# A change to a kernel

A Trainium2 kernel in Tile. Each change is traced through the code before it is run; then its result is given, and at the end why.

## The inputs

From the reference program:

~~~python
D_MODEL = 1024
BATCH = 1
SEQ = 128
DEPTH = 2
DEC_BATCH = 1
DEC_SEQ = 512
PAST_LEN = 256
GRID_W = 64
N_HEADS = 16
HEAD_DIM = D_MODEL // N_HEADS
ATTN_SCALE = HEAD_DIM ** -0.5
WIN_ROWS = 8
WIN_COLS = 16
Q_BLOCK = 128
D_LRU = D_MODEL
LRU_BLOCKS = 8
LRU_BLOCK_W = D_LRU // LRU_BLOCKS
CONV_W = 4
LRU_C = 8.0
D_FF = -(-(8 * D_MODEL) // (3 * 256)) * 256
N_MOD = 6
N_ATTN = (DEPTH + 1) // 2
N_LRU = DEPTH // 2
RMS_EPS = 1e-6
NEG_INF = -1e30
kernel_name = 'hybrid_na_rglru_flow_step'
_drawn_inputs = setup_inputs
def setup_inputs(seed: int = 0) -> dict:
    key = jax.random.key(seed)
    ks = jax.random.split(key, 32)
    f32 = jnp.float32
    def nrm(k, shape, scale):
        return jax.random.normal(k, shape, f32) * scale
    D = D_MODEL
    u = jax.random.uniform(ks[20], (N_LRU, 2, D_LRU), f32, 0.9, 0.999)
    a0 = u ** (1.0 / LRU_C)
    return {
        'x_prompt': nrm(ks[0], (BATCH, SEQ, D), 1.0),
        'x_sample': nrm(ks[1], (DEC_BATCH, DEC_SEQ, D), 1.0),
        'c': nrm(ks[2], (DEC_BATCH, D), 1.0),
        'cache_k': nrm(ks[3], (DEC_BATCH, N_ATTN, PAST_LEN, N_HEADS, HEAD_DIM), 1.0),
        'cache_v': nrm(ks[4], (DEC_BATCH, N_ATTN, PAST_LEN, N_HEADS, HEAD_DIM), 1.0),
        'state_h': nrm(ks[5], (DEC_BATCH, N_LRU, 2, D_LRU), 0.5),
        'c_ctx': nrm(ks[6], (D,), 1.0),
        'norm_g': 1.0 + nrm(ks[7], (DEPTH, 2, D), 0.02),
        'w_mod': nrm(ks[8], (DEPTH, D, N_MOD * D), 0.5 * D ** -0.5),
        'b_mod': nrm(ks[9], (DEPTH, N_MOD * D), 0.02),
        'attn_w_qkv': nrm(ks[10], (N_ATTN, D, 3 * D), D ** -0.5),
        'attn_w_o': nrm(ks[11], (N_ATTN, D, D), D ** -0.5),
        'attn_rpb': nrm(ks[12], (N_ATTN, N_HEADS, 2 * WIN_ROWS - 1, 2 * WIN_COLS - 1), 0.1),
        'lru_w_in': nrm(ks[13], (N_LRU, D, 2 * D_LRU), D ** -0.5),
        'lru_conv_w': nrm(ks[14], (N_LRU, CONV_W, D_LRU), CONV_W ** -0.5),
        'lru_conv_b': nrm(ks[15], (N_LRU, D_LRU), 0.02),
        'lru_w_a': nrm(ks[16], (N_LRU, 2, LRU_BLOCKS, LRU_BLOCK_W, LRU_BLOCK_W), LRU_BLOCK_W ** -0.5),
        'lru_b_a': nrm(ks[17], (N_LRU, 2, D_LRU), 0.02),
        'lru_w_i': nrm(ks[18], (N_LRU, 2, LRU_BLOCKS, LRU_BLOCK_W, LRU_BLOCK_W), LRU_BLOCK_W ** -0.5),
        'lru_b_i': nrm(ks[19], (N_LRU, 2, D_LRU), 0.02),
        'lru_lam': jnp.log(a0) - jnp.log1p(-a0),
        'lru_w_out': nrm(ks[21], (N_LRU, D_LRU, D), D_LRU ** -0.5),
        'ffn_w_gu': nrm(ks[22], (DEPTH, D, 2 * D_FF), D ** -0.5),
        'ffn_w_down': nrm(ks[23], (DEPTH, D_FF, D), D_FF ** -0.5),
        'final_g': 1.0 + nrm(ks[24], (D,), 0.02),
    }
def setup_inputs(seed=0):
    import zlib
    import numpy as np
    out = dict(_drawn_inputs(seed))
    spreads = {}
    factors = {'norm_g': 3.054,
     'attn_rpb': 8.0,
     'lru_b_a': 22.344,
     'lru_b_i': 7.759,
     'final_g': 7.905,
     'cache_k': 8.0,
     'cache_v': 8.0}
    for name, (base, spread) in spreads.items():
        noise = np.random.default_rng([zlib.crc32(name.encode()), seed]).standard_normal(out[name].shape)
        drawn = base * np.exp(spread * noise) if base else spread * noise
        out[name] = __import__('jax').numpy.asarray(drawn.astype(out[name].dtype))
    for name, factor in factors.items():
        out[name] = (out[name] * factor).astype(out[name].dtype)
    return out
~~~

## The kernel

This version passes the check below.

~~~python
from contextlib import ExitStack, contextmanager
import numpy as np
import concourse.bass as bass
import concourse.tile as tile
from concourse import mybir
from concourse.masks import make_identity
F32 = mybir.dt.float32
F32R = mybir.dt.float32r
AF = mybir.ActivationFunctionType
ALU = mybir.AluOpType
AX = mybir.AxisListType
P = 128
D = 1024
KT = D // P
NLAT = 512
NTOK = 640
NT = NTOK // P
CHUNKS = ((0, 256), (256, 640))
EVEN = ((0, 320), (320, 640))
ROWS = 8
NH = 16
HD = 64
FF = 2816
NF = FF // P
PAST = 256
EPS = 1e-6
NEG = -1e30
QW = 512
VW = 256
LW = 643
NLT = 9
C0 = 515
NSW = 6
DVEB = (0, 1)
XO = ((0, 1), (2,), (3,), (4,))
COLS = ["ng00", "ng01", "ng10", "ng11", "cw0", "cw1", "cw2", "cw3", "cb",
        "ba0", "ba1", "bi0", "bi1", "lam0", "lam1", "h0", "h1", "bsh", "bsc"]
CI = {n: i for i, n in enumerate(COLS)}
def _lay(inp):
    g = {k: np.asarray(v) for k, v in inp.items()}
    def colmajor(v):
        return v.reshape(KT, P).T
    ng, cw = g["norm_g"], g["lru_conv_w"][0]
    vecs = [ng[0, 0], ng[0, 1], ng[1, 0], ng[1, 1], cw[0], cw[1], cw[2], cw[3], g["lru_conv_b"][0],
            g["lru_b_a"][0, 0], g["lru_b_a"][0, 1], g["lru_b_i"][0, 0], g["lru_b_i"][0, 1],
            g["lru_lam"][0, 0], g["lru_lam"][0, 1], g["state_h"][0, 0, 0], g["state_h"][0, 0, 1],
            g["b_mod"][0, :D], g["b_mod"][0, D:2 * D]]
    cols = np.concatenate([colmajor(v) for v in vecs], axis=1)
    rpb = g["attn_rpb"][0]
    def toeplitz(lo, hi, fill):
        e = np.full((NH, ROWS, 47, ROWS), fill, np.float32)
        for r in range(ROWS):
            e[:, r, lo + 23:hi + 24, :] = rpb[:, 7 - r:15 - r, lo + 15:hi + 16].transpose(0, 2, 1)
        return e
    mask = np.zeros((P, 2, 32), np.float32)
    for i, c0 in enumerate((0, 48)):
        for cl in range(16):
            c = c0 + cl
            st = min(max(c - 8, 0), 48)
            for j in range(32):
                k = c0 - 8 + j
                if not st <= k < st + 16:
                    mask[(15 - cl) * 8:(16 - cl) * 8, i, j] = NEG
    arr = {
        "xp": g["x_prompt"].reshape(P, D),
        "xs": g["x_sample"].reshape(NLAT, D),
        "cc": np.stack([g["c"].reshape(KT, P), g["c_ctx"].reshape(KT, P)]).reshape(2 * KT, P),
        "ck": g["cache_k"].reshape(PAST, D),
        "cv": g["cache_v"].reshape(PAST, D),
        "wm": g["w_mod"],
        "bm": g["b_mod"],
        "wqkv": g["attn_w_qkv"][0],
        "wo": g["attn_w_o"][0],
        "wi": g["lru_w_in"][0],
        "wa": g["lru_w_a"][0],
        "wx": g["lru_w_i"][0],
        "wlo": g["lru_w_out"][0],
        "gu": g["ffn_w_gu"],
        "dn": g["ffn_w_down"],
        "fg": g["final_g"].reshape(1, D),
        "cols": cols,
        "etoe": toeplitz(-15, 15, 0.0),
        "emid": toeplitz(-8, 7, NEG),
        "mask": mask.reshape(P, 64),
    }
    return {k: np.ascontiguousarray(v) for k, v in arr.items()}
OUTS = {"yp": (P, D), "ys": (NLAT, D), "nk": (P, D), "nv": (P, D), "nh": (2 * KT, P)}
class _Step:
    def __init__(self, ctx, nc, tc, i, o):
        self.ctx, self.nc, self.tc, self.i, self.o = ctx, nc, tc, i, o
        self.main = ctx.enter_context(tc.tile_pool(name="main", bufs=1))
        self.psum = ctx.enter_context(tc.tile_pool(name="psg", bufs=3, space=bass.MemoryType.PSUM))
        self.n, self.ng, self.nu = 0, 0, 0
        self.pbufs = {}
    def nm(self, s):
        self.n += 1
        return f"{s}_{self.n}"
    def t(self, shape, dt, tag, bufs=1, pool=None):
        return (pool or self.main).tile(shape, dt, tag=tag, name=self.nm(tag), bufs=bufs)
    def ps(self, tag=None):
        tag = tag if tag in self.ptags else self.ptags[0]
        return self.pp.tile([P, 512], F32, tag=tag, name=self.nm(tag), bufs=self.pbufs[tag])
    def pg(self, mx=True):
        self.ng += 1
        if mx and "mx" in self.pbufs and self.ng % 5 in (1, 3):
            return self.ps("mx")
        return self.psum.tile([P, 512], F32, tag="mm", name=self.nm("mm"), bufs=3)
    @contextmanager
    def phase(self, name, **tags):
        with self.tc.tile_pool(name="ps" + name, bufs=1, space=bass.MemoryType.PSUM) as self.pp, \
                self.tc.tile_pool(name=name, bufs=1) as self.sb:
            self.wx, self.quota, self.dve_hi = [tags.pop(t, 0) for t in ("wx", "quota", "dve_hi")]
            self.ptags, self.pbufs = list(tags), tags
            yield self.sb
    def big(self, dt=F32R):
        return self.t([P, KT, NTOK], dt, "big", 4)
    def unit(self, src, a, b):
        nc = self.nc
        raw = self.t([P, a, b], F32, "raw", 3)
        nc.sync.dma_start(raw, src)
        self.nu += 1
        if self.wx and self.nu % 3 == 0:
            hi = self.t([P, a, b], F32R, "whx", self.wx, self.sb)
            lo = self.t([P, a, b], F32R, "wlx", self.wx, self.sb)
        else:
            hi = self.t([P, a, b], F32R, "whi", 4)
            lo = self.t([P, a, b], F32R, "wlo", 4)
        if self.dve_hi:
            nc.vector.tensor_copy(hi, raw)
        else:
            nc.scalar.copy(hi, raw)
        nc.vector.tensor_tensor(lo, raw, hi.bitcast(F32), ALU.subtract)
        return hi, lo
    def ws(self, w, c0, xhi, xlo, evac, fill=1, chunks=CHUNKS):
        nc = self.nc
        hi, lo = self.unit(w[:, c0:c0 + P].rearrange("(k p) n -> p k n", p=P), KT, P)
        self.fill(fill)
        for t0, t1 in chunks:
            ps = self.pg()[:, :t1 - t0]
            s = slice(t0, t1)
            for k in range(KT):
                nc.tensor.matmul(ps, hi[:, k], xhi[:, k, s], start=(k == 0), stop=False)
                nc.tensor.matmul(ps, hi[:, k], xlo[:, k, s], start=False, stop=False)
                nc.tensor.matmul(ps, lo[:, k], xhi[:, k, s], start=False, stop=(k == KT - 1))
            evac(t0, s, ps)
    def ast(self, w, r0, nk, c0, qw, xhi, xlo, evac):
        nc = self.nc
        us = []
        for k0 in range(0, nk, D // qw):
            kn = min(D // qw, nk - k0)
            u = self.unit(w[r0 + k0 * P:r0 + (k0 + kn) * P, c0:c0 + qw].rearrange("(k p) n -> p k n", p=P), kn, qw)
            us += [(u[0][:, j], u[1][:, j]) for j in range(kn)]
        for tk in range(NT):
            ps = self.pg(c0 > 0)
            s = slice(tk * P, tk * P + P)
            for k in range(nk):
                hi, lo = us[k]
                nc.tensor.matmul(ps[:, :qw], xhi[:, k, s], hi, start=(k == 0), stop=False)
                nc.tensor.matmul(ps[:, :qw], xhi[:, k, s], lo, start=False, stop=False)
                nc.tensor.matmul(ps[:, :qw], xlo[:, k, s], hi, start=False, stop=(k == nk - 1))
            evac(tk, ps[:, :qw])
    def mod_half(self, l, c0):
        nc = self.nc
        acc = self.t([P, 2, 512], F32, "macc", 1)
        nc.gpsimd.memset(acc, 0.0)
        for s in range(2):
            nc.sync.dma_start(acc[0:1, s, :], self.i["bm"][l:l + 1, c0:c0 + 512])
        for k in range(KT):
            w = self.t([P, 512], F32, "mraw", 3)
            nc.sync.dma_start(w, self.i["wm"][l, k * P:(k + 1) * P, c0:c0 + 512])
            for s in range(2):
                nc.vector.scalar_tensor_tensor(acc[:, s], w, self.cs[:, s * KT + k:s * KT + k + 1], acc[:, s], ALU.mult, ALU.add)
            yield
        self.acc = acc
    def mod_cols(self, l, j0, out):
        for h in range(2):
            yield from self.mod_half(l, j0 * D + h * 512)
            for s in range(2):
                self.cols_of(self.acc[:, s], out[:, s, h * 4:h * 4 + 4])
    def mod_ss(self, l, j0, nsub):
        B = self.t([P, 2, KT], F32, f"B{l}{nsub}", 1)
        yield from self.mod_cols(l, j0, B)
        A = self.t([P, 2, KT], F32, f"A{l}{nsub}", 1)
        yield from self.mod_cols(l, j0 + 1, A)
        self.fin_A(A, l, nsub)
        self.AB[l, nsub] = (A, B)
    def mod_gate(self, l, j):
        G = self.t([P, 2, KT], F32, f"G{l}{j}", 1)
        yield from self.mod_cols(l, j, G)
        self.gcols[l, j] = G
    def gate(self, key):
        nc = self.nc
        G = self.need(self.gcols, key)
        ps = self.ps()
        nc.tensor.transpose(ps[:2 * KT, :P], G.rearrange("p s k -> p (s k)"), self.ident)
        row = self.t([2 * KT, P], F32, "grow", 1)
        nc.vector.tensor_copy(row, ps[:2 * KT, :P])
        gd = self.dram.tile([2 * KT, P], F32, tag="gd", name=self.nm("gd"), bufs=2)
        nc.sync.dma_start(gd, row)
        g = self.t([P, 2, D], F32, "gate", 1)
        nc.sync.dma_start(g, gd.rearrange("(o a) b -> o (a b)", o=1).broadcast_to([P, 2 * D]))
        return g
    def modulations(self):
        yield from self.mod_gate(0, 2)
        yield from self.mod_ss(0, 3, 1)
        yield from self.mod_gate(0, 5)
        yield from self.mod_ss(1, 0, 0)
        yield from self.mod_ss(1, 3, 1)
        yield from self.mod_gate(1, 2)
        yield from self.mod_gate(1, 5)
    def fill(self, n):
        for _ in range(min(n, self.quota)):
            self.quota -= 1
            next(self.mods, None)
    def need(self, d, key):
        while key not in d:
            next(self.mods)
        return d[key]
    def fin_A(self, A, l, nsub):
        g = self.col(f"ng{l}{nsub}")
        for s in range(2):
            self.nc.vector.scalar_tensor_tensor(A[:, s], A[:, s], 1.0, g, ALU.add, ALU.mult)
    def col(self, n, f=None):
        c = CI[n] * KT
        return self.cols[:, c:c + KT] if f is None else self.cols[:, c + f:c + f + 1]
    def start(self, xT, hi, lo, sp):
        nc = self.nc
        csv = self.cs.rearrange("p (s k) -> p k s", s=2)
        b1 = self.t([P, KT], F32, "b1", 1)
        nc.vector.tensor_scalar(b1, self.col("bsc"), 1.0, None, ALU.add)
        big = self.big(F32).rearrange("p k t -> p (k t)")
        free = [big[:, j * D:j * D + D] for j in range(5)]
        gt = self.t([P, 2, D], F32, "gate", 1)
        free += [gt[:, 0], gt[:, 1]]
        def tile_x(tk):
            self.tok_dma(nc.sync, tk, self.x[tk], self.i["xs"], self.i["xp"], True)
            xh, r = self.rstd(tk)
            nc.scalar.activation(xh, self.x[tk], AF.Identity, scale=r)
            for h in range(2):
                ps = self.ps()
                for j in range(4):
                    k = h * 4 + j
                    nc.tensor.transpose(ps[:, j * P:j * P + P], xh[:, k * P:k * P + P], self.ident)
                nc.scalar.copy(xT[:, h * 4:h * 4 + 4, tk * P:tk * P + P], ps.rearrange("p (j t) -> p j t", j=4))
        for blk in range(4):
            dve = blk in DVEB
            if dve:
                acc = self.t([P, 2, 256], F32, "sacc", 2, sp)
                nc.gpsimd.memset(acc, 0.0)
            pm = self.ps("sc")
            pn = None if dve else self.ps("sh")
            for h in range(2):
                for j in range(2):
                    if blk == 0:
                        for tk in XO[2 * h + j]:
                            tile_x(tk)
                    w = (free.pop() if free else self.t([P, D], F32, "sw", NSW, sp)).rearrange("p (k n) -> p k n", k=4)
                    c0 = j * D + blk * 256
                    nc.sync.dma_start(w, self.i["wm"][0, h * 512:h * 512 + 512, c0:c0 + 256].rearrange("(k p) n -> p k n", p=P))
                    for k4 in range(4):
                        kk = 4 * h + k4
                        if j or not dve:
                            m = pm if j else pn
                            nc.tensor.matmul(m[:2, 0:256], csv[:, kk], w[:, k4], start=(kk == 0), stop=(kk == KT - 1))
                        else:
                            for s in range(2):
                                nc.vector.scalar_tensor_tensor(acc[:, s], w[:, k4], csv[:, kk, s:s + 1], acc[:, s], ALU.mult, ALU.add)
            row = self.t([2, 512], F32, "srow", 2, sp)
            nc.scalar.copy(row[:, 0:256], pm[:2, 0:256])
            if not dve:
                nc.vector.tensor_copy(row[:, 256:512], pn[:2, 0:256])
            pt = self.ps()
            for q in range(2 if dve else 4):
                nc.tensor.transpose(pt[:, 2 * q:2 * q + 2], row[:, q * P:q * P + P], self.ident[:2, :2])
            Bt = pt[:, 4:8].rearrange("p (k s) -> p s k", s=2)
            if dve:
                pb = self.ps()
                for q in range(4):
                    nc.tensor.transpose(pb[:, q * P:q * P + P], acc[:, q // 2, (q % 2) * P:(q % 2) * P + P], self.ident)
                Bt = self.t([P, 2, 2], F32, "b0", 2)
                nc.vector.tensor_reduce(Bt, pb.rearrange("p (s k q) -> p s k q", s=2, k=2), AX.X, ALU.add)
            for kb in range(2):
                k = 2 * blk + kb
                A = self.t([P, 2], F32, "a0", 2)
                B = self.t([P, 2], F32, "b00", 2)
                nc.vector.tensor_scalar(A, pt[:, 2 * kb:2 * kb + 2], b1[:, k:k + 1], self.col("ng00", k), ALU.add, ALU.mult)
                nc.vector.tensor_scalar(B, Bt[:, :, kb], self.col("bsh", k), None, ALU.add)
                for s, sl in ((0, slice(0, NLAT)), (1, slice(NLAT, NTOK))):
                    v = xT[:, k, sl]
                    if k % 2:
                        nc.scalar.activation(v, v, AF.Identity, scale=A[:, s:s + 1], bias=B[:, s:s + 1])
                    else:
                        nc.vector.tensor_scalar(v, v, A[:, s:s + 1], B[:, s:s + 1], ALU.mult, ALU.add)
                self.split(hi[:, k], lo[:, k], xT[:, k])
    def cols_of(self, acc, out):
        ps = self.ps()
        for j in range(4):
            self.nc.tensor.transpose(ps[:, j * P:j * P + P], acc[:, j * P:j * P + P], self.ident)
        self.nc.vector.tensor_reduce(out, ps.rearrange("p (j q) -> p j q", j=4), AX.X, ALU.add)
    def rstd(self, tk):
        nc = self.nc
        xh = self.t([P, D], F32, "xhat", 2, self.sb)
        ss = self.t([P, 1], F32, "ss", 2)
        nc.scalar.activation(xh, self.x[tk], AF.Square, accum_out=ss)
        v = self.t([P, 1], F32, "var", 2)
        nc.vector.tensor_scalar(v, ss, 1.0 / D, EPS, ALU.mult, ALU.add)
        r = self.t([P, 1], F32, "rs", 2)
        nc.gpsimd.tensor_tensor(r, v, self.mhalf, ALU.pow)
        return xh, r
    def norm_head(self, tk):
        nc = self.nc
        xh, r = self.rstd(tk)
        nc.vector.tensor_scalar(xh, self.x[tk], r, None, ALU.mult)
        pss = []
        for h in range(2):
            ps = self.ps()
            for j in range(4):
                k = h * 4 + j
                nc.tensor.transpose(ps[:, j * P:j * P + P], xh[:, k * P:k * P + P], self.ident)
            pss.append(ps)
        return pss
    def norm_tail(self, tk, pss, AB, hi, lo):
        nc = self.nc
        A, B = AB
        s = 1 if tk == NT - 1 else 0
        for h in range(2):
            ps = pss[h]
            tt = self.t([P, 4, P], F32, "tt", 2, self.sb)
            for j in range(4):
                k = h * 4 + j
                if j % 2 == 0:
                    nc.scalar.activation(tt[:, j], ps[:, j * P:j * P + P], AF.Identity, scale=A[:, s, k:k + 1], bias=B[:, s, k:k + 1])
                else:
                    nc.vector.tensor_scalar(tt[:, j], ps[:, j * P:j * P + P], A[:, s, k:k + 1], B[:, s, k:k + 1], ALU.mult, ALU.add)
            hs = hi[:, h * 4:h * 4 + 4, tk * P:tk * P + P]
            nc.scalar.copy(hs, tt)
            nc.vector.tensor_tensor(lo[:, h * 4:h * 4 + 4, tk * P:tk * P + P], tt, hs.bitcast(F32), ALU.subtract)
    def norm(self, tk, AB, hi, lo):
        self.norm_tail(tk, self.norm_head(tk), AB, hi, lo)
    def residual(self, tk, q0, ps, gate, last):
        nc = self.nc
        s = 1 if tk == NT - 1 else 0
        d = self.t([P, QW], F32, "res", 2, self.sb)
        nc.vector.tensor_tensor(d, ps, gate[:, s, q0:q0 + QW], ALU.mult)
        xs = self.x[tk][:, q0:q0 + QW]
        (nc.vector if last else nc.gpsimd).tensor_tensor(xs, xs, d, ALU.add)
    def project(self, w, r0, nk, hi, lo, gk, after=None):
        gate = self.gates.pop(gk) if gk in self.gates else self.gate(gk)
        for q in range(D // QW):
            last = q == D // QW - 1
            def evac(tk, ps):
                self.residual(tk, q * QW, ps, gate, last)
                if last and after is not None:
                    after(tk)
            self.ast(w, r0, nk, q * QW, QW, hi, lo, evac)
    def qk(self, p, hi, lo, ap):
        nc = self.nc
        Q = self.t([P, NTOK], F32, "Q", 1, ap)
        Qr = Q[:, 0:NLAT].rearrange("p (b c r) -> p b c r", b=4, r=ROWS)[:, :, ::-1]
        def cr(v):
            return v.rearrange("p (c r) -> p c r", r=ROWS)
        K = self.t([P, 960], F32, "K", 1, ap)
        def eq(t0, s, ps):
            if t0 == 0:
                nc.vector.tensor_scalar(Qr[:, 3, 8:16], cr(ps[:, 0:64]), 0.125, None, ALU.mult)
                for b in range(2):
                    nc.scalar.mul(Qr[:, b], cr(ps[:, 64 + b * P:192 + b * P]), 0.125)
            else:
                nc.scalar.mul(Qr[:, 2], cr(ps[:, 0:128]), 0.125)
                nc.vector.tensor_scalar(Qr[:, 3, 0:8], cr(ps[:, 128:192]), 0.125, None, ALU.mult)
                nc.scalar.mul(Q[:, NLAT:NTOK], ps[:, 192:320], 0.125)
        def ek(t0, s, ps):
            if t0 == 0:
                nc.scalar.copy(K[:, 0:320], ps)
                nc.vector.tensor_copy(K[:, 512:576], ps[:, 0:64])
            else:
                nc.scalar.copy(K[:, 320:512], ps[:, 0:192])
                nc.vector.tensor_copy(K[:, 832:960], ps[:, 192:320])
        self.ws(self.i["wqkv"], p * P, hi, lo, eq, 3, EVEN)
        self.ws(self.i["wqkv"], D + p * P, hi, lo, ek, 3, EVEN)
        ck = self.t([P, 2, P], F32, "ck", 1, ap)
        nc.sync.dma_start(ck, self.i["ck"][:, p * P:p * P + P].rearrange("(c t) n -> t c n", t=P))
        ps = self.ps()
        for c in range(2):
            nc.tensor.transpose(ps[:, c * P:c * P + P], ck[:, c], self.ident)
        nc.vector.tensor_copy(K[:, 576:832], ps[:, 0:256])
        kp = self.ps()
        nc.tensor.transpose(kp[:, 0:P], K[:, 832:960], self.ident)
        nk = self.t([P, P], F32, "nk", 1, ap)
        nc.vector.tensor_copy(nk, kp[:, 0:P])
        nc.sync.dma_start(self.o["nk"][:, p * P:p * P + P], nk)
        QS = self.t([P, 2, NTOK], F32R, "QS", 2, ap)
        KS = self.t([P, 2, 960], F32R, "KS", 2, ap)
        KL = self.t([P, 960], F32R, "KL", 2, ap)
        for S, v, lo in ((QS, Q, Q), (KS, K, KL)):
            for a in range(2):
                hp = slice(a * HD, a * HD + HD)
                nc.scalar.copy(S[hp, a], v[hp])
                nc.vector.tensor_tensor(lo[hp], v[hp], S[hp, a].bitcast(F32), ALU.subtract)
        for S, lo in ((QS, Q), (KS, None)):
            for a in range(2):
                hp = slice(a * HD, a * HD + HD)
                op = slice(HD - a * HD, P - a * HD)
                nc.sync.dma_start(S[op, a].bitcast(F32), (lo[hp] if lo is not None else S[hp, a].bitcast(F32)))
        return QS, KS, KL
    def vq(self, q, hi, lo, V):
        nc = self.nc
        def ev(tk, ps):
            if tk % 2:
                nc.scalar.copy(V[:, tk, q * VW:q * VW + VW], ps)
            else:
                nc.vector.tensor_copy(V[:, tk, q * VW:q * VW + VW], ps)
        self.ast(self.i["wqkv"], 0, KT, 2 * D + q * VW, VW, hi, lo, ev)
    def keys(self, k, b):
        w = k[:, b * P:b * P + 256]
        return bass.AP(tensor=w.tensor, offset=w.offset, ap=[list(w.ap[0]), [576 - b * P, 2], [1, 256]])
    def attend(self, p, QS, KS, KL, V, O, ap):
        nc = self.nc
        cv = self.t([P, 2, P], F32, "cv", 2, ap)
        nc.sync.dma_start(cv, self.i["cv"][:, p * P:p * P + P].rearrange("(c t) n -> t c n", t=P))
        bts = []
        for a in range(2):
            h = 2 * p + a
            bt = self.t([P, 4, 256], F32, "bt", 2, ap)
            nc.gpsimd.memset(bt[:, 3], 0.0)
            for sl, e in ((0, "etoe"), (1, "emid"), (2, "etoe")):
                E = self.i[e]
                nc.sync.dma_start(bt[:, sl], bass.AP(tensor=E.tensor, offset=h * 3008, ap=[[8, 16], [376, 8], [1, 256]]))
            for e, sl in enumerate((0, 2)):
                bv = bt[:, sl].rearrange("p (c r) -> p c r", r=ROWS)
                mv = self.mask[:, 32 * e:32 * e + 32].unsqueeze(2).broadcast_to([P, 32, ROWS])
                nc.gpsimd.tensor_tensor(bv, bv, mv, ALU.add)
            bts.append(bt)
        for b in range(4):
            slot = (0, 1, 1, 2)[b]
            pts = []
            sps = [self.ps("sp") for a in range(2)]
            for a in range(2):
                nc.tensor.matmul(sps[a], QS[:, a, b * P:b * P + P], self.keys(KS[:, a], b), start=True, stop=False)
            for a in range(2):
                hp = slice(a * HD, a * HD + HD)
                nc.tensor.matmul(sps[a], QS[hp, a, b * P:b * P + P], self.keys(KL[hp], b), start=False, stop=True)
            for a in range(2):
                sp = sps[a]
                s = self.t([P, 512], F32, "S", 3, ap)
                nm = self.t([P, 1], F32, "nm", 3, ap)
                nc.vector.tensor_tensor_reduce(s.rearrange("p (a k) -> p a k", a=2), sp.rearrange("p (a k) -> p a k", a=2),
                                               bts[a][:, slot::3 - slot], -1.0, 3e38, ALU.add, ALU.min, accum_out=nm)
                sm = self.t([P, 1], F32, "sm", 3, ap)
                nc.scalar.activation(s, s, AF.Exp, scale=-1.0, bias=nm, accum_out=sm)
                rc = self.t([P, 1], F32, "rc", 3, ap)
                nc.vector.reciprocal(rc, sm)
                nc.vector.tensor_scalar(s, s, rc, None, ALU.mult)
                tp = self.ps()
                for j in range(4):
                    nc.tensor.transpose(tp[:, j * P:j * P + P], s[:, j * P:j * P + P], self.ident)
                pt = self.t([P, 512], F32, "PT", 2, ap)
                nc.scalar.copy(pt, tp)
                pts.append(pt)
            op = self.ps("op")
            for j in range(4):
                for a in range(2):
                    hp = slice(a * HD, a * HD + HD)
                    if j < 2:
                        v = V[:, (b + j) % 4, p * P + a * HD:p * P + a * HD + HD]
                    else:
                        v = cv[:, j - 2, hp]
                    nc.tensor.matmul(op[hp, 0:P], v, pts[a][:, j * P:j * P + P], start=(j == 0), stop=(j == 3))
            orv = op[:, 0:P].rearrange("p (c r) -> p c r", r=ROWS)[:, ::-1]
            for c0, c1, t0 in ((0, 16, 64 + b * P),) if b < 3 else ((0, 8, 448), (8, 16, 0)):
                ov = O[:, p, t0:t0 + (c1 - c0) * ROWS].rearrange("p (c r) -> p c r", r=ROWS)
                nc.vector.tensor_copy(ov, orv[:, c0:c1])
        mx = self.t([P, 2], F32, "mx", 2, ap)
        s = self.t([P, 2, P], F32, "S", 3, ap)
        sm = self.t([P, 2], F32, "sm2", 2, ap)
        sps = []
        for a in range(2):
            hp = slice(a * HD, a * HD + HD)
            sp = self.ps("sp")
            nc.tensor.matmul(sp[:, 0:P], QS[:, a, NLAT:NTOK], KS[:, a, 832:960], start=True, stop=False)
            nc.tensor.matmul(sp[:, 0:P], QS[hp, a, NLAT:NTOK], KL[hp, 832:960], start=False, stop=True)
            nc.vector.tensor_reduce(mx[:, a:a + 1], sp[:, 0:P], AX.X, ALU.max)
            sps.append(sp)
        nc.vector.tensor_scalar(mx, mx, -1.0, None, ALU.mult)
        for a in range(2):
            nc.scalar.activation(s[:, a], sps[a][:, 0:P], AF.Exp, bias=mx[:, a:a + 1], accum_out=sm[:, a:a + 1])
        nc.vector.reciprocal(sm, sm)
        tp = self.ps()
        for a in range(2):
            nc.vector.tensor_scalar(s[:, a], s[:, a], sm[:, a:a + 1], None, ALU.mult)
            nc.tensor.transpose(tp[:, a * P:a * P + P], s[:, a], self.ident)
        pt = self.t([P, 256], F32, "PT", 2, ap)
        nc.scalar.copy(pt, tp[:, 0:256])
        op = self.ps("op")
        for a in range(2):
            hp = slice(a * HD, a * HD + HD)
            nc.tensor.matmul(op[hp, 0:P], V[:, 4, p * P + a * HD:p * P + a * HD + HD], pt[:, a * P:a * P + P], start=True, stop=True)
        nc.vector.tensor_copy(O[:, p, 512:640], op[:, 0:P])
    def ffn(self, l, hi, lo, fp, after, mid=None):
        nc = self.nc
        f0 = 0
        for ci, n in enumerate((8, 7, 7)):
            hhi = self.big()
            hlo = self.big()
            for j in range(n):
                f = f0 + j
                sg = self.t([P, NTOK], F32, "sg", 2, fp)
                def eg(t0, s, ps):
                    nc.scalar.activation(sg[:, s], ps, AF.Silu)
                def eu(t0, s, ps):
                    nc.vector.tensor_tensor(sg[:, s], sg[:, s], ps, ALU.mult)
                    self.split(hhi[:, j, s], hlo[:, j, s], sg[:, s])
                self.ws(self.i["gu"][l], f * P, hi, lo, eg, 3 * (f > 1))
                self.ws(self.i["gu"][l], FF + f * P, hi, lo, eu, 2 * (f > 1))
            if ci == 2 and mid is not None:
                mid()
            self.project(self.i["dn"][l], f0 * P, n, hhi, hlo, (l, 5), after if ci == 2 else None)
            f0 += n
    def lru_prep(self, pool):
        nc = self.nc
        c = CI["lam0"] * KT
        lam = self.t([P, 2 * KT], F32, "lam", 1, pool)
        nc.sync.dma_start(lam, self.i["cols"][:, c:c + 2 * KT])
        n = 2 * KT
        def sm(tag):
            return self.t([P, n], F32, tag, 1)
        ab = sm("l_ab")
        nc.vector.tensor_scalar(ab, lam, -1.0, None, ALU.mult)
        mx = sm("l_mx")
        nc.vector.tensor_scalar(mx, ab, 0.0, None, ALU.max)
        nc.vector.tensor_tensor(ab, ab, lam, ALU.min)
        y = sm("l_y")
        nc.scalar.activation(y, ab, AF.Exp)
        den = sm("l_den")
        nc.vector.tensor_scalar(den, y, 2.0, None, ALU.add)
        nc.vector.reciprocal(den, den)
        z = sm("l_z")
        nc.vector.tensor_tensor(z, y, den, ALU.mult)
        z2 = sm("l_z2")
        nc.vector.tensor_tensor(z2, z, z, ALU.mult)
        pl = sm("l_pl")
        nc.vector.memset(pl, 1.0 / 19)
        for c in range(17, 0, -2):
            nc.vector.tensor_tensor(pl, pl, z2, ALU.mult)
            nc.vector.tensor_scalar(pl, pl, 1.0 / c, None, ALU.add)
        nc.vector.tensor_tensor(pl, pl, z, ALU.mult)
        sp = sm("l_sp")
        nc.vector.scalar_tensor_tensor(sp, pl, 2.0, mx, ALU.mult, ALU.add)
        self.sp4 = sm("l_sp4")
        nc.vector.tensor_scalar(self.sp4, sp, 4.0, None, ALU.mult)
        self.sm4 = sm("l_sm4")
        nc.vector.tensor_scalar(self.sm4, sp, -4.0, None, ALU.mult)
        self.hb = self.t([P, 4 * KT], F32, "l_hb", 1)
        c = CI["ba0"] * KT
        nc.vector.tensor_scalar(self.hb, self.cols[:, c:c + 4 * KT], 0.5, None, ALU.mult)
    def lru_xr(self, f, hi, lo, lp):
        nc = self.nc
        xr = self.t([P, 648], F32, "xr", 2, lp)
        nc.gpsimd.memset(xr[:, 0:2], 0.0)
        nc.gpsimd.memset(xr[:, 514:517], 0.0)
        nc.gpsimd.memset(xr[:, 645:646], 0.0)
        nat = xr[:, 2:514].rearrange("p (r c) -> p c r", r=ROWS)
        def ev(t0, s, ps):
            if t0 == 0:
                nc.vector.tensor_copy(nat[:, 56:64], ps[:, 0:64].rearrange("p (c r) -> p c r", r=ROWS))
                nc.scalar.copy(nat[:, 0:24], ps[:, 64:256].rearrange("p (c r) -> p c r", r=ROWS))
            else:
                nc.scalar.copy(nat[:, 24:56], ps[:, 0:256].rearrange("p (c r) -> p c r", r=ROWS))
                nc.vector.tensor_copy(xr[:, 517:645], ps[:, 256:384])
        self.ws(self.i["wi"], D + f * P, hi, lo, ev)
        return xr
    def lru_a(self, f, xr, lp):
        nc = self.nc
        gw = self.t([P, 2, 2, P], F32, "gw", 1, lp)
        for w, n in enumerate(("wa", "wx")):
            nc.sync.dma_start(gw[:, w], self.i[n][:, f].rearrange("d k j -> k d j"))
        xc = self.t([P, LW], F32, "xc", 2, lp)
        nc.vector.tensor_scalar(xc, xr[:, 0:LW], self.col("cw0", f), self.col("cb", f), ALU.mult, ALU.add)
        for j in range(1, 4):
            nc.vector.scalar_tensor_tensor(xc, xr[:, j:j + LW], self.col(f"cw{j}", f), xc, ALU.mult, ALU.add)
        def lt():
            return self.t([P, 2, LW], F32, "lt", NLT, lp)
        tr, ti = lt(), lt()
        for w, tl in enumerate((tr, ti)):
            for d in range(2):
                c = (w * 2 + d) * KT + f
                ps = self.pp.tile([P, 1024], F32, tag="gp", name=self.nm("gp"), bufs=2)
                for s0, s1 in ((0, 512), (512, LW)):
                    nc.tensor.matmul(ps[:, s0:s1], gw[:, w, d], xc[:, s0:s1], start=True, stop=True)
                nc.scalar.activation(tl[:, d], ps[:, 0:LW], AF.Tanh, scale=0.5, bias=self.hb[:, c:c + 1])
        return lt, tr, ti, xc
    def lru_b(self, f, lt, tr, ti, xc):
        nc = self.nc
        a = lt()
        for d in range(2):
            s4 = self.sp4[:, d * KT + f:d * KT + f + 1]
            n4 = self.sm4[:, d * KT + f:d * KT + f + 1]
            nc.scalar.activation(a[:, d], tr[:, d], AF.Exp, scale=n4, bias=n4)
            nc.scalar.activation(tr[:, d], tr[:, d], AF.Tanh, scale=s4, bias=s4)
        a2 = lt()
        nc.gpsimd.tensor_tensor(a2, a, a, ALU.mult)
        nc.vector.scalar_tensor_tensor(tr, a2, 1.0, tr, ALU.add, ALU.mult)
        for d in range(2):
            nc.vector.scalar_tensor_tensor(ti[:, d], ti[:, d], 1.0, xc, ALU.add, ALU.mult)
        nc.scalar.activation(tr, tr, AF.Sqrt, scale=0.25)
        nc.vector.tensor_tensor(ti, ti, tr, ALU.mult)
        return a, ti, tr
    def lru_c(self, f, a, ti, h, yhi, ylo):
        nc = self.nc
        for d in range(2):
            st = self.st[:, d * KT + f:d * KT + f + 1]
            for sl, init in ((slice(0, NLAT), self.col(f"h{d}", f)), (slice(C0, LW), 0.0)):
                v = [t[:, d, sl] if d == 0 else t[:, d, sl][:, ::-1] for t in (h, a, ti)]
                nc.vector.tensor_tensor_scan(*v, init, ALU.mult, ALU.add)
            e = LW - 1 if d == 0 else C0
            nc.gpsimd.tensor_copy(st, h[:, d, e:e + 1])
        y = ti[:, 0, 0:NTOK]
        G = ti[:, 1, 0:NTOK]
        fn, bn = [h[:, d, 0:NLAT].rearrange("p (r c) -> p c r", r=ROWS) for d in range(2)]
        for c0, c1, q0 in ((56, 64, 0), (0, 56, 64)):
            yv = y[:, q0:q0 + (c1 - c0) * ROWS].rearrange("p (c r) -> p c r", r=ROWS)
            nc.gpsimd.tensor_tensor(yv, fn[:, c0:c1], bn[:, c0:c1], ALU.add)
        nc.gpsimd.tensor_tensor(y[:, NLAT:NTOK], h[:, 0, C0:LW], h[:, 1, C0:LW], ALU.add)
        return y, G
    def lru_d(self, f, y, G, yhi, ylo):
        self.nc.vector.tensor_tensor(G, yhi[:, f].bitcast(F32), ylo[:, f].bitcast(F32), ALU.add)
        self.nc.vector.tensor_tensor(y, y, G, ALU.mult)
        self.split(yhi[:, f], ylo[:, f], y)
    def split(self, hi, lo, v):
        self.nc.scalar.copy(hi, v)
        self.nc.vector.tensor_tensor(lo, v, hi.bitcast(F32), ALU.subtract)
    def lru_gate(self, f, hi, lo, yhi, ylo, lp):
        nc = self.nc
        def ev(t0, s, ps):
            G = self.t([P, 384], F32, "gl", 2, lp)[:, :s.stop - s.start]
            nc.scalar.activation(G, ps, AF.Gelu_apprx_tanh)
            self.split(yhi[:, f, s], ylo[:, f, s], G)
        self.ws(self.i["wi"], f * P, hi, lo, ev)
    def finish(self, tk):
        nc = self.nc
        xh, r = self.rstd(tk)
        nc.vector.scalar_tensor_tensor(xh, self.x[tk], r, self.fg, ALU.mult, ALU.mult)
        self.tok_dma(nc.sync, tk, xh, self.o["ys"], self.o["yp"], False)
    def tok_dma(self, eng, tk, tl, lat, ctx, load):
        if tk == NT - 1:
            parts = [(tl, ctx)]
        else:
            v = lat.rearrange("(r c) d -> c r d", r=ROWS)
            if tk == 0:
                parts = [(tl[0:64], v[56:64]), (tl[64:128], v[0:8])]
            else:
                parts = [(tl, v[16 * tk - 8:16 * tk + 8])]
        for s, d in parts:
            if load:
                eng.dma_start(s, d)
            else:
                eng.dma_start(d, s)
    def new_x(self, st):
        pool = st.enter_context(self.tc.tile_pool(name="x", bufs=1))
        self.x = [self.t([P, D], F32, f"x{tk}", 1, pool) for tk in range(NT)]
    def run(self):
        nc, tc, i, o = self.nc, self.tc, self.i, self.o
        ccr = self.t([2 * KT, P], F32, "ccr", 1)
        nc.sync.dma_start(ccr, i["cc"])
        self.cols = self.t([P, len(COLS) * KT], F32, "cols", 1)
        nc.scalar.dma_start(self.cols, i["cols"])
        self.ident = self.t([P, P], F32, "ident", 1)
        make_identity(nc, self.ident)
        self.mhalf = self.t([P, 1], F32, "mhalf", 1)
        nc.vector.memset(self.mhalf, -0.5)
        nc.scalar.activation(self.t([P, 1], F32, "dum", 1), self.mhalf, AF.Silu)
        self.st = self.t([P, 2 * KT], F32, "st", 1)
        self.cs = self.t([P, 2 * KT], F32, "cs", 1)
        pc = self.pg()
        nc.tensor.transpose(pc[:, :2 * KT], ccr, self.ident[:2 * KT, :2 * KT])
        nc.scalar.activation(self.cs, pc[:, :2 * KT], AF.Silu)
        self.dram = dram = self.ctx.enter_context(tc.tile_pool(name="dram", bufs=1, space=bass.MemoryType.DRAM))
        xpool = ExitStack()
        self.new_x(xpool)
        self.mask = self.t([P, 64], F32, "mask", 1)
        nc.scalar.dma_start(self.mask, i["mask"])
        self.AB, self.gcols, self.gates = {}, {}, {}
        xhi = self.big()
        xlo = self.big()
        with self.phase("start", at=3, sc=1, sh=1) as sp:
            self.start(self.big(F32), xhi, xlo, sp)
        xpool.close()
        self.mods = self.modulations()
        V = self.big(F32)
        V = V.rearrange("p k t -> p (k t)").rearrange("p (t d) -> p t d", t=NT)
        O = self.big(F32)
        with self.phase("attn", tp=2, sp=2, op=1, quota=48) as ap:
            QK = self.qk(0, xhi, xlo, ap)
            self.vq(0, xhi, xlo, V)
            for p in range(8):
                if p == 1:
                    self.lru_prep(ap)
                self.attend(p, *QK, V, O, ap)
                if p < 7:
                    QK = self.qk(p + 1, xhi, xlo, ap)
                    if p % 2 == 1:
                        self.vq((p + 1) // 2, xhi, xlo, V)
            nc.sync.dma_start(o["nv"], V[:, 4])
            ohi = self.big()
            olo = self.big()
            for k in range(KT):
                nc.scalar.copy(ohi[:, k], O[:, k])
                nc.vector.tensor_tensor(olo[:, k], O[:, k], ohi[:, k].bitcast(F32), ALU.subtract)
        xhi = self.big()
        xlo = self.big()
        nx = {}
        def mid():
            nx["hi"] = self.big()
            nx["lo"] = self.big()
        self.new_x(xpool)
        for tk in range(NT):
            self.tok_dma(nc.sync, tk, self.x[tk], i["xs"], i["xp"], True)
        with self.phase("ffn0", at=3, mx=2, wx=2, quota=96) as fp:
            self.project(i["wo"], 0, KT, ohi, olo, (0, 2), lambda tk: self.norm(tk, self.need(self.AB, (0, 1)), xhi, xlo))
            xd = [dram.tile([P, D], F32, tag=f"xd{tk}", name=f"xd{tk}") for tk in range(NT)]
            def after(tk):
                self.norm(tk, self.need(self.AB, (1, 0)), nx["hi"], nx["lo"])
                nc.sync.dma_start(xd[tk], self.x[tk])
            self.ffn(0, xhi, xlo, fp, after, mid)
        xpool.close()
        xhi, xlo = nx["hi"], nx["lo"]
        yhi = self.big()
        ylo = self.big()
        with self.phase("lru", at=1, dve_hi=1) as lp:
            A, B = {}, {}
            xr = self.lru_xr(0, xhi, xlo, lp)
            for t in range(KT + 2):
                if t < KT:
                    A[t] = self.lru_a(t, xr, lp)
                if t + 1 < KT:
                    xr = self.lru_xr(t + 1, xhi, xlo, lp)
                if 0 <= t - 2:
                    C = self.lru_c(t - 2, *B.pop(t - 2), yhi, ylo)
                if 0 <= t - 1 < KT:
                    B[t - 1] = self.lru_b(t - 1, *A.pop(t - 1))
                g = t if t < 2 else t - 2
                if t < 2 or g > 1:
                    self.lru_gate(g, xhi, xlo, yhi, ylo, lp)
                if 0 <= t - 2:
                    self.lru_d(t - 2, *C, yhi, ylo)
            ps = self.ps()
            nc.tensor.transpose(ps[:2 * KT, :P], self.st, self.ident)
            sto = self.t([2 * KT, P], F32, "sto", 1, lp)
            nc.vector.tensor_copy(sto, ps[:2 * KT, :P])
            nc.sync.dma_start(o["nh"], sto)
        xhi = self.big()
        xlo = self.big()
        self.new_x(self.ctx)
        for tk in range(NT):
            nc.sync.dma_start(self.x[tk], xd[tk])
        with self.phase("ffn1", at=3, mx=2, wx=2, quota=16) as fp:
            self.project(i["wlo"], 0, KT, yhi, ylo, (1, 2), lambda tk: self.norm(tk, self.need(self.AB, (1, 1)), xhi, xlo))
            def load_fg():
                self.fg = self.t([P, D], F32, "macc", 1)
                nc.sync.dma_start(self.fg, i["fg"].broadcast_to([P, D]))
            self.ffn(1, xhi, xlo, fp, self.finish, load_fg)
def build(nc, tc, i, o):
    with ExitStack() as ctx:
        _Step(ctx, nc, tc, i, o).run()
def kernel(**inputs):
    import concourse.bacc as _bacc
    from concourse.bass_utils import run_bass_kernel_spmd as _run
    nc = _bacc.Bacc("TRN2", target_bir_lowering=False, num_devices=1)
    arrays = _lay(inputs)
    ins = {k: nc.dram_tensor(f"in_{k}", v.shape, F32, kind="ExternalInput").ap() for k, v in arrays.items()}
    outs = {k: nc.dram_tensor(f"out_{k}", s, F32, kind="ExternalOutput").ap() for k, s in OUTS.items()}
    with tile.TileContext(nc) as tc:
        build(nc, tc, ins, outs)
    r = _run(nc, [{f"in_{k}": v for k, v in arrays.items()}], core_ids=[0]).results[0]
    return (r["out_yp"].reshape(1, P, D), r["out_ys"].reshape(1, NLAT, D),
            r["out_nk"].reshape(1, 1, P, NH, HD), r["out_nv"].reshape(1, 1, P, NH, HD),
            r["out_nh"].reshape(1, 1, 2, D))
~~~

## The check

Each version is built for the chip and then run in the instruction-level simulator with its race detector on. The run must end, and the outputs must be finite and agree with the reference within bounds. A version can fail by a data race, a semaphore race, a deadlock, NaN or inf, wrong values, a read of memory that it has not written, or a refusal by the build. The simulator fills memory that was never written with NaN and refuses most reads of bytes that still belong to an earlier tile. Tile gives a tile its slot at its first write; tiles of one tag take their slots in the order in which the code first writes them, while other ready work may be reordered; a deadlock over slots is found when the kernel is built.

## Change 1, to the kernel above

~~~diff
--- before.py
+++ after.py
@@ -30,6 +30,8 @@
 LW = 643
 NLT = 9
 C0 = 515
+GP = 5
+GL = 4
 NSW = 6
 DVEB = (0, 1)
 XO = ((0, 1), (2,), (3,), (4,))
@@ -555,7 +557,7 @@
         nc.vector.tensor_scalar(self.hb, self.cols[:, c:c + 4 * KT], 0.5, None, ALU.mult)
     def lru_xr(self, f, hi, lo, lp):
         nc = self.nc
-        xr = self.t([P, 648], F32, "xr", 2, lp)
+        xr = self.t([P, 648], F32, "xr", 2, self.lx)
         nc.gpsimd.memset(xr[:, 0:2], 0.0)
         nc.gpsimd.memset(xr[:, 514:517], 0.0)
         nc.gpsimd.memset(xr[:, 645:646], 0.0)
@@ -632,7 +634,7 @@
     def lru_gate(self, f, hi, lo, yhi, ylo, lp):
         nc = self.nc
         def ev(t0, s, ps):
-            G = self.t([P, 384], F32, "gl", 2, lp)[:, :s.stop - s.start]
+            G = self.t([P, 384], F32, "gl", 2, self.lx)[:, :s.stop - s.start]
             nc.scalar.activation(G, ps, AF.Gelu_apprx_tanh)
             self.split(yhi[:, f, s], ylo[:, f, s], G)
         self.ws(self.i["wi"], f * P, hi, lo, ev)
@@ -695,6 +697,8 @@
             for p in range(8):
                 if p == 1:
                     self.lru_prep(ap)
+                if p == GP:
+                    self.gates[0, 2] = self.gate((0, 2))
                 self.attend(p, *QK, V, O, ap)
                 if p < 7:
                     QK = self.qk(p + 1, xhi, xlo, ap)
@@ -712,11 +716,15 @@
         def mid():
             nx["hi"] = self.big()
             nx["lo"] = self.big()
+        lpool = ExitStack()
+        self.lx = lpool.enter_context(tc.tile_pool(name="lx", bufs=1))
         self.new_x(xpool)
         for tk in range(NT):
             self.tok_dma(nc.sync, tk, self.x[tk], i["xs"], i["xp"], True)
-        with self.phase("ffn0", at=3, mx=2, wx=2, quota=96) as fp:
+        with self.phase("ffn0", at=3, mx=2, wx=1, quota=96) as fp:
+            wx, self.wx = self.wx, 0
             self.project(i["wo"], 0, KT, ohi, olo, (0, 2), lambda tk: self.norm(tk, self.need(self.AB, (0, 1)), xhi, xlo))
+            self.wx = wx
             xd = [dram.tile([P, D], F32, tag=f"xd{tk}", name=f"xd{tk}") for tk in range(NT)]
             def after(tk):
                 self.norm(tk, self.need(self.AB, (1, 0)), nx["hi"], nx["lo"])
@@ -730,6 +738,8 @@
             A, B = {}, {}
             xr = self.lru_xr(0, xhi, xlo, lp)
             for t in range(KT + 2):
+                if t == GL:
+                    self.gates[1, 2] = self.gate((1, 2))
                 if t < KT:
                     A[t] = self.lru_a(t, xr, lp)
                 if t + 1 < KT:
@@ -748,13 +758,16 @@
             sto = self.t([2 * KT, P], F32, "sto", 1, lp)
             nc.vector.tensor_copy(sto, ps[:2 * KT, :P])
             nc.sync.dma_start(o["nh"], sto)
+        lpool.close()
         xhi = self.big()
         xlo = self.big()
         self.new_x(self.ctx)
         for tk in range(NT):
             nc.sync.dma_start(self.x[tk], xd[tk])
         with self.phase("ffn1", at=3, mx=2, wx=2, quota=16) as fp:
+            wx, self.wx = self.wx, 0
             self.project(i["wlo"], 0, KT, yhi, ylo, (1, 2), lambda tk: self.norm(tk, self.need(self.AB, (1, 1)), xhi, xlo))
+            self.wx = wx
             def load_fg():
                 self.fg = self.t([P, D], F32, "macc", 1)
                 nc.sync.dma_start(self.fg, i["fg"].broadcast_to([P, D]))
~~~

### Trace

1. The diff in order.
 - New constants `GP = 5` and `GL = 4`.
 - `xr` (2 slots of 2592 B) and `gl` (2 slots of 1536 B) move from the `lru` pool to `self.lx`.
 - `self.gate((0, 2))` is called in `attn` at p = 5. It touches the tags `grow`, `gd` and `gate`, and a `tp` bank.
 - Pool `lx` opens before the x pool and closes after `lru`.
 - `ffn0` goes from `wx=2` to `wx=1`, so `whx` and `wlx` have one slot each. `self.wx` is 0 during the `wo` projection.
 - `self.gate((1, 2))` is called in `lru` at t = 4, through bank `at`.
 - `ffn1` keeps `wx=2`, with `self.wx` 0 during the `wlo` projection.

2. Is `gcols[0, 2]` ready at p = 5? Each half in `mod_half` yields 8 times, so a gate takes 16 yields and stores its result on the next call. Six `qk` calls have run by then, each with two fills of 3, which gives 36 calls of `next`. The key appears on the 17th. `need` would advance the generator in any case.

3. Is `gcols[1, 2]` ready at t = 4 of `lru`? Attention spends its 48 calls. The need for `AB[0, 1]` makes one more (49), and `ffn0` fills 96 (its loops offer 20·5 = 100), which makes 145. Gate (1,2) ends after 16+32+16+32+32+16 = 144 yields and is stored by call 145. It is present, and the `lru` call adds no `next`.

4. Does the single `gate` slot collide? Its writes, in code order, are the scratch `gt` of `start`, (0,2), the three (0,5) copies of `ffn0`, (1,2), then `ffn1`. (0,2) is popped by `self.gates.pop(gk)` and last read by the `wo` residuals, before a (0,5) tile is written. (1,2) follows the last `ffn0` residual. The PSUM transposes are copied out by `nc.vector.tensor_copy(row, ps[:2 * KT, :P])`, which the Trainium skill allows for VectorE, and DMA then reads SBUF. These moves close.

5. Pool nesting: `lx` opens, x opens, `ffn0` opens and closes, x closes, `lru` opens and closes, `lx` closes. That is last-in first-out, and `self.lx` is set before `lru_xr(0, ...)`. Each `xr` tile still has its pads set by memset and its body written by `ev` before `lru_a` reads it.

6. Space. `lx` is 2·2592 + 2·1536 = 8256 B. Dropping one slot each of `whx` and `wlx` frees 8192 B, so `ffn0` grows by 64 B.
 - Main is about 149,800 B: `big` 81,920, `raw` 12,288, `whi` and `wlo` 32,768, `macc` 4096, `mraw` 6144, `gate` 8192, and about 4400 of small tiles.
 - The `ffn0` total adds x 20,480, `xhat` 8192, `tt` 4096, `res` 4096, `sg` 5120, the extra weights 8192 and `lx` 8256, which makes about 208,230 B.
 - The `lru` phase had about 212,200 B before and keeps it, since its two tags only moved.

 208,230 is below that, and the Trainium skill gives about 208 KiB (212,992 B). It fits.

7. Can one `whx` slot serve the down projections? `unit` picks it by `if self.wx and self.nu % 3 == 0`, and `ast` collects every unit of a half before its matmuls. With `qw = 512`, `D // qw` is 2, so n = 8 and n = 7 both give four units. Each is read by every `tk`. Four consecutive numbers hold two multiples of 3 when the first is one.

8. Counting `self.nu`:
 - Attention: 8 `qk` calls of 2 units make 16, and 4 `vq` calls of 2 units make 8, total 24.
 - `wo`: units 25–28 and 29–32, with `wx` 0, so they use the four `whi` slots exactly.
 - ci = 0: 16 `ws` units, to 48. The down halves are 49–52 (only 51) and 53–56 (only 54).
 - ci = 1: 14 `ws` units, to 70. The halves are 71–74 (only 72) and 75–78 (75 and 78).
 - ci = 2: 14 `ws` units, to 92. The halves are 93–96 (93 and 96) and 97–100 (only 99).

 Two halves therefore want two `whx` tiles at once.

9. Half 75–78, q = 1. Unit 75 holds k = 0, 1 and unit 78 holds k = 6. Unit 78 cannot be written until the matmuls of all five `tk` have read unit 75. Could those run first? Here `self.pg(c0 > 0)` allows `mx`. Any five consecutive `self.ng` values give two `mx` tiles and three `mm`, matching 2 and 3 slots. All five groups can open in separate banks, do k = 0 to 5, and release unit 75 if ready matmuls are reordered. Unit 78 can then be written. This half alone does not prove a cycle.

10. Half 93–96, q = 0 of ci = 2. Now `c0` is 0, so `pg(False)` always returns `mm`, with `bufs=3`.
 - tk 0, 1 and 2 take the three banks and can run k = 0 to 5 from units 93, 94 and 95.
 - Their k = 6 matmuls, which carry the stop, need unit 96.
 - The first write of unit 96 is `nc.scalar.copy(hi, raw)` into the only `whx` slot, held by unit 93.
 - Unit 93 is free only after tk 3 and tk 4 have read it at k = 0 and 1.
 - tk 3 needs an `mm` bank, and the first is freed only when `residual` has read the finished sum of tk 0.
 - That sum needs unit 96.

 The cycle is 96 → 93 → tk 3's bank → tk 0's sum → 96.

11. Can reordering open that cycle? There is no fourth `mm` slot, tk 3 cannot take `mx`, and the evacuation of tk 0 must follow its last matmul. `wlx` has one slot too, with the same holder. The `mid()` tiles and the modulation fills free neither a weight nor a bank here. At `wx=2`, units 93 and 96 took separate slots, so this wait is new. No schedule avoids it.

12. Remaining places: `ffn1` still has two slots. Its `wlo` halves use four `whi` slots for four units, and the next half waits only for completed earlier matmuls. No fault appears there.

13. The early gates, the moved pools and the space all close. The certain fault is the slot cycle in the first half of the third `ffn0` down projection. Tile should find it when it allocates slots during the build, before any value is computed. The forecast is a deadlock.

Verdict before the run: it deadlocks (chance of passing: 4 in 100).

### Result

The version deadlocked.

~~~text
DeadlockException: Deadlock detected!
Tile xr_1652_9542 (needed by I-9543, InstMemset from kernel.py::561) is waiting for a slot of tag 'xr' of pool 'lx' (bufs=2); all of that tag's slots are held by xr_1617_9298, xr_1631_9388.
Tile whx_1541_8844 (needed by I-8846, InstTensorCopy from kernel.py::133) is waiting for a slot of tag 'whx' of pool 'ffn0' (bufs=1); all of that tag's slots are held by whx_1532_8826.
Tile macc_1946_11667 (needed by I-11668, InstMemset from kernel.py::167) is waiting for a slot of tag 'macc' of pool 'main' (bufs=1); all of that tag's slots are held by macc_1516_8692.
Tile raw_1618_9302 (needed by I-9303, InstDMACopy from kernel.py::122) is waiting for a slot of tag 'raw' of pool 'main' (bufs=3); all of that tag's slots are held by raw_1540_8842, raw_1559_8985, raw_1562_8991.
Tile whi_1563_8993 (needed by I-8995, InstTensorCopy from kernel.py::133) is waiting for a slot of tag 'whi' of pool 'main' (bufs=4); all of that tag's slots are held by whi_1535_8832, whi_1538_8838, whi_1554_8975, whi_1557_8981.
Tile mraw_1961_11804 (needed by I-11805, InstDMACopy from kernel.py::172) is waiting for a slot of tag 'mraw' of pool 'main' (bufs=3); all of that tag's slots are held by mraw_1947_11671, mraw_1953_11733, mraw_1954_11737.
Tile mm_1549_8923 (needed by I-8924, InstMatmult from kernel.py::160) is waiting for a slot of tag 'mm' of pool 'psg' (bufs=3); all of that tag's slots are held by mm_1543_8848, mm_1545_8873, mm_1547_8898.
If the tiles on a line above must be live at the same time, raise bufs= for their tag or give some of them another tag.
  line 785, in kernel: with tile.TileContext(nc) as tc:
~~~

## Trying a fix

Step 10 found this cycle. `whx_1541_8844` is unit 96, its slot held by unit 93's `whx_1532_8826`. `mm_1549_8923` is tk 3's bank, with tk 0 to 2 holding `mm_1543`, `mm_1545` and `mm_1547`. Each down half's four units need slots together; `whi` has four.

~~~diff
--- before.py
+++ after.py
@@ -517,5 +517,7 @@
             if ci == 2 and mid is not None:
                 mid()
+            wx, self.wx = self.wx, 0
             self.project(self.i["dn"][l], f0 * P, n, hhi, hlo, (l, 5), after if ci == 2 else None)
+            self.wx = wx
             f0 += n
     def lru_prep(self, pool):
~~~

With `self.wx` at 0, all four units of a down half take `whi` and `wlo`, so each waits only for matmuls of earlier halves or `ws` calls. The `ws` units keep the single `whx` slot and use one unit at a time. No tile is added, so `ffn0` stays near 208,230 B. The remaining risk is a fault that the deadlock hid, in the moved `xr` and `gl` tiles or the early gate of `lru`; their order looks sound. Chance of passing: 90 in 100.

The patched version passed the check.

The pass confirms that the slot cycle is gone, and that the moved pools, the early gates and the space get through the check; it was not run on a chip. The patch cures the fault: the four units of a half take the four `whi` and `wlo` slots. The try's sentence that each down half's four units need slots together is too strict: with five banks to open, as in the half 75–78, a later unit can take the slot of an earlier one once all five `tk` have read it. It gives up `whx` and `wlx` for every down projection, also in `ffn1`, where two slots had sufficed. The printed code shows no other place to mend.

## Why change 1 failed

The rule comes from the message: a tag's slots must cover the tiles that must be live at the same time. Before the change, `wx=2` did that for `whx` and `wlx`, since four consecutive unit numbers hold at most two multiples of 3. One slot still serves the `ws` calls of `ffn0`, because each collects only one unit before its matmuls.

On a chip. The build stops while the instructions are being ordered, so no program exists and nothing reaches a chip.

The trace in hindsight. Steps 8 and 10 hold and decided it. Recounted, units 33–48 serve the first gate/up group, 57–70 the second and 79–92 the third, so the halves 75–78 and 93–96 each want two `whx` tiles, and only the latter is confined to three `mm` banks.

The result settles step 9's open doubt. The lowest-numbered waiting tile belongs to the half 93–96, so half 75–78 had got past its own shortage with two `mx` and three `mm` banks.

The failing version never reached a run that could test the early gates or the moved pools. The patched version keeps both and passed, which bears out steps 4 to 6 as far as the check goes. The counts of steps 2 and 3 rest on the printed loops, since `need` would have advanced the generator had a key been missing.

To carry over. When a change cuts the slots of a tag that units take by a running counter, count the counter through every loop and find the group that collects more tiles of the tag than it has slots before its matmuls. Then compare that group's outstanding accumulators with the PSUM slots it may use, since too few banks turn the shortage into a cycle.
